# A change to a kernel

A Trainium2 kernel in raw Bass. Each change is traced through the code before it is run; then its result is given, and at the end why.

## The inputs

From the reference program:

~~~python
D_MODEL = 1024
BATCH = 1
SEQ = 128
DEPTH = 1
DEC_BATCH = 1
DEC_SEQ = 512
PAST_LEN = 128
GRID_W = 64
N_HEADS = 6
HEAD_DIM = 64
V_DIM = 2 * HEAD_DIM
ATTN_QK_WIDTH = N_HEADS * 2 * HEAD_DIM
ATTN_V_WIDTH = N_HEADS * V_DIM
N_FOURIER_GROUPS = 4
FOURIER_GROUP_DIM = 64
FOURIER_WIDTH = N_FOURIER_GROUPS * FOURIER_GROUP_DIM
IN_WIDTH = 2 * ATTN_QK_WIDTH + ATTN_V_WIDTH + FOURIER_WIDTH + 2 * D_MODEL
N_EXPERTS = 16
CAPACITY_FACTOR = 2
D_FF = 2816
ROPE_THETA = 10000.0
Q_BLOCK = 128
EPS = 1e-6
SUBLN_EPS = 1e-5
N_MOD = 6
kernel_name = 'hybrid_diffusion_diffattn_fnet_ec'
_drawn_inputs = setup_inputs
def setup_inputs(seed: int = 0) -> dict:
    key = jax.random.key(seed)
    ks = jax.random.split(key, 32)
    f32 = jnp.float32
    nrm = lambda k, shape, s: jax.random.normal(k, shape, f32) * s
    return {
        'x_prompt': nrm(ks[0], (BATCH, SEQ, D_MODEL), 1.0),
        'x_sample': nrm(ks[1], (DEC_BATCH, DEC_SEQ, D_MODEL), 1.0),
        'c': nrm(ks[2], (DEC_BATCH, D_MODEL), 1.0),
        'cache_k': nrm(ks[3], (DEC_BATCH, DEPTH, N_HEADS, PAST_LEN, 2 * HEAD_DIM), 1.0),
        'cache_v': nrm(ks[4], (DEC_BATCH, DEPTH, N_HEADS, PAST_LEN, V_DIM), 1.0),
        'c_ctx': nrm(ks[5], (D_MODEL,), 1.0),
        'w_mod': nrm(ks[6], (DEPTH, D_MODEL, N_MOD * D_MODEL), 0.5 * D_MODEL ** -0.5),
        'b_mod': nrm(ks[7], (DEPTH, N_MOD * D_MODEL), 0.02),
        'g_pre_mix': 1.0 + nrm(ks[8], (DEPTH, D_MODEL), 0.02),
        'g_post_mix': 1.0 + nrm(ks[9], (DEPTH, D_MODEL), 0.02),
        'g_pre_ffn': 1.0 + nrm(ks[10], (DEPTH, D_MODEL), 0.02),
        'g_post_ffn': 1.0 + nrm(ks[11], (DEPTH, D_MODEL), 0.02),
        'w_in': nrm(ks[12], (DEPTH, D_MODEL, IN_WIDTH), D_MODEL ** -0.5),
        'lam_q1': nrm(ks[13], (DEPTH, HEAD_DIM), 0.1),
        'lam_k1': nrm(ks[14], (DEPTH, HEAD_DIM), 0.1),
        'lam_q2': nrm(ks[15], (DEPTH, HEAD_DIM), 0.1),
        'lam_k2': nrm(ks[16], (DEPTH, HEAD_DIM), 0.1),
        'g_subln': 1.0 + nrm(ks[17], (DEPTH, V_DIM), 0.02),
        'w_proj_attn': nrm(ks[18], (DEPTH, ATTN_V_WIDTH, D_MODEL), ATTN_V_WIDTH ** -0.5),
        'w_proj_fourier': nrm(ks[19], (DEPTH, FOURIER_WIDTH, D_MODEL), FOURIER_WIDTH ** -0.5),
        'w_out': nrm(ks[20], (DEPTH, D_MODEL, D_MODEL), D_MODEL ** -0.5),
        'w_router': nrm(ks[21], (DEPTH, D_MODEL, N_EXPERTS), D_MODEL ** -0.5),
        'w_gate': nrm(ks[22], (DEPTH, N_EXPERTS, D_MODEL, D_FF), D_MODEL ** -0.5),
        'w_up': nrm(ks[23], (DEPTH, N_EXPERTS, D_MODEL, D_FF), D_MODEL ** -0.5),
        'w_down': nrm(ks[24], (DEPTH, N_EXPERTS, D_FF, D_MODEL), D_FF ** -0.5),
    }
def setup_inputs(seed=0):
    import zlib
    import numpy as np
    out = dict(_drawn_inputs(seed))
    spreads = {}
    factors = {'g_post_ffn': 8.0, 'lam_k1': 2.902, 'lam_k2': 2.874, 'g_subln': 3.295}
    for name, (base, spread) in spreads.items():
        noise = np.random.default_rng([zlib.crc32(name.encode()), seed]).standard_normal(out[name].shape)
        drawn = base * np.exp(spread * noise) if base else spread * noise
        out[name] = __import__('jax').numpy.asarray(drawn.astype(out[name].dtype))
    for name, factor in factors.items():
        out[name] = (out[name] * factor).astype(out[name].dtype)
    return out
~~~

## The kernel

This version passes the check below. Parts that the changes do not touch are left out, as marked.

~~~python
from contextlib import ExitStack
import math
import numpy as np
import concourse.bass as bass
from concourse import mybir
F32 = mybir.dt.float32
F32R = mybir.dt.float32r
U32 = mybir.dt.uint32
I32 = mybir.dt.int32
ALU = mybir.AluOpType
ACT = mybir.ActivationFunctionType
AXX = mybir.AxisListType.X
P = 128
D = 1024
KD = D // P
LAT = 512
CTX = 128
TOK = LAT + CTX
NT = TOK // P
NL = LAT // P
H = 6
DH = 64
# ... lines 23 to 29 left out
E_ = 16
# ... lines 31 to 35 left out
CL = 2 * LAT // E_
CC = 2 * CTX // E_
CT = CL + CC
NMOD = 6
NMB = 6
NB = (NMOD * D - NMB * 512) // P
NH = NB // 2
# ... lines 43 to 48 left out
CP = 96
# ... lines 50 to 52 left out
def constants():
    tok = np.arange(LAT)
    half = DH // 4
    fr = 10000.0 ** (-np.arange(half) / half)
    ang = np.stack([np.outer(tok // GRID_W, fr), np.outer(tok % GRID_W, fr)], 1)
    cos = np.repeat(np.cos(ang)[:, :, None, :], 2, 2)
    sin = np.stack([-np.sin(ang), np.sin(ang)], 2)
    rope = np.stack([cos.reshape(LAT, DH), sin.reshape(LAT, DH)], 1)
    def dft(n):
        a = 2 * np.pi * (np.outer(np.arange(n), np.arange(n)) % n) / n
        return np.cos(a), np.sin(a)
    def seq(n):
        c, s = dft(n)
        return np.stack([c, s], 1) / math.sqrt(n * FD)
    c, s = dft(FD)
    chan = np.concatenate([np.kron(np.eye(2), c), np.kron(np.eye(2), -s)], 1)
# ... lines 69 to 76 stand in the diff
        return np.asarray(v, dtype=np.float32).reshape(-1, P).T
    parts = [np.eye(P, dtype=np.float32)]
    parts += [col(i[n]) for n in ("b_mod", "g_pre_mix", "g_post_mix", "g_pre_ffn", "g_post_ffn", "c", "c_ctx", "g_subln")]
    return np.concatenate(parts, 1)
def lam_rows(i):
    lam = np.concatenate([np.asarray(i[n])[0] for n in ("lam_q1", "lam_k1", "lam_q2", "lam_k2")])
    return np.tile(lam, (P, 1))
def router_blocks(w_router):
    return np.asarray(w_router)[0].reshape(KD, P, E_).transpose(1, 0, 2).reshape(P, KD * E_)
# ... lines 86 to 117 left out
def modulation_rows(w_mod):
    rows = np.asarray(w_mod)[0][:, NMB * 512:].T.reshape(NH, 2, P, D).transpose(0, 2, 1, 3)
    return np.ascontiguousarray(rows).reshape(NH, P, 2 * D)
def condition_rows(i):
    rows = np.concatenate([np.asarray(i["c"]).reshape(-1), np.asarray(i["c_ctx"]).reshape(-1)])
    return np.tile(rows, (P, 1))
def program(nc, a, o):
# ... lines 125 to 127 left out
    with ExitStack() as ctx:
        def at(name, off, shape, dt=F32):
            return nc.alloc_sbuf_tensor_at(name, shape, dt, offset=SB0 + off)
        def sem(name):
            return ctx.enter_context(nc.semaphore(name))
        ps = ctx.enter_context(nc.psum_tensor("ps", [P, 8, 512], F32))
        xn_dram = nc.dram_tensor("xn_dram", [4 * TOK, 256], F32)
        ysum_dram = nc.dram_tensor("ysum_dram", [TOK, D], F32)
        x1_dram = nc.dram_tensor("x1_dram", [2 * TOK, 512], F32)
        gg_dram = nc.dram_tensor("gg_dram", [2 * KD, P], F32)
        RING = 135168
# ... lines 139 to 145 left out
        x1 = at("x1", RING, [P, NT, D])
# ... lines 147 to 217 left out
        xe = at("xe", E0, [P, 3, 256])
        xs = at("xs", E0 + 47104, [P, 3, 256])
        fG = at("fG", E0 + 11264, [E_, 3, 4, 32])
        yrA, yrB = at("yrA", E0 + 4096, [P, 512]), at("yrB", E0 + 6144, [P, 512])
        xeT = at("xeT", E0 + 8192, [P, KD, CP])
# ... lines 223 to 235 left out
        idx_r, idxR = at("idx_r", E0 + 52032, [CT, 1], I32), at("idxR", E0 + 52064, [CT, E_], I32)
        idx_sB = [at(f"idx_sB{n}", E0 + 51936 + 32 * n, [CC, 1], I32) for n in range(2)]
# ... lines 238 to 250 stand in the diff
            off = S0[0]
            S0[0] += (int(np.prod(shape[1:])) * 4 + 31) // 32 * 32
            return at(name, off, shape, dt)
        par = small("par", [P, 225])
        ident, pT = par[:, 0:P], par[:, P:P + 97]
        w_r = small("w_r", [P, KD, E_])
        modT = small("modT", [P, NMOD * KD, 2])
        A1, A2 = small("A1", [P, 2, KD]), small("A2", [P, 2, KD])
# ... lines 259 to 263 left out
        ss2, rs2 = small("ss2", [P, NT]), small("rs2", [P, NT])
# ... lines 265 to 268 left out
        idxT = small("idxT", [P, 3, E_], I32)
        idx_g = [small(f"idx_g{g}", [P, 1], I32) for g in range(3)]
        assert SB0 + S0[0] <= 229344, S0[0]
        G_PRE_MIX, G_POST_MIX, G_PRE_FFN, G_POST_FFN, C_COL = 48, 56, 64, 72, 80
        SH1, SC1, GT1, SH2, SC2, GT2 = (KD * i for i in range(NMOD))
# ... lines 274 to 305 left out
        y_done, y_used, x1_ready, x1_sq, x1_T = (
            sem(n) for n in ("y_done", "y_used", "x1_ready", "x1_sq", "x1_T"))
        h2_a, h2_v, lg_done, lneg_ready, lexp_ready, aff_ready, affT_done, affT_used = (
            sem(n) for n in ("h2_a", "h2_v", "lg_done", "lneg_ready", "lexp_ready", "aff_ready", "affT_done", "affT_used"))
        x2_stored = [sem(f"x2_stored{i}") for i in range(2)]
# ... lines 311 to 315 left out
        yb_low, yb_high = sem("yb_low"), sem("yb_high")
        w_ld = [sem(f"w_ld{i}") for i in range(RS)]
# ... lines 318 to 326 stand in the diff
        f_sq, f_ready, out_stored, prompt_stored = (sem(n) for n in ("f_sq", "f_ready", "out_stored", "prompt_stored"))
        ctx_summed, ld_f, ld_half = sem("ctx_summed"), sem("ld_f"), sem("ld_half")
# ... lines 329 to 335 left out
        x_mul, x_add = sem("x_mul"), sem("x_add")
        N_M1 = 4
        ROUND = [0, 2, 1, 3] + list(range(4, NMB))
        INP = [FW] + 6 * [HALF]
# ... lines 340 to 347 stand in the diff
            return slab[i] if i < 3 else slab_x if i == 3 else slab_y
        UNITS = [("f", 0, c, t) for t in (0, NL) for c in range(2)]
# ... lines 350 to 358 left out
        QK = [u for u, x in enumerate(UNITS) if x[0] in "qk"]
# ... lines 360 to 428 left out
        def home(t):
            return t if t == NL else NL - 1 - t
# ... lines 431 to 437 left out
        def val(e, per, c):
            return e[0] * per + (e[1] * per + c)
# ... lines 440 to 463 left out
        def weights(x):
# ... lines 465 to 467 left out
            m, half = pair_of[x]
# ... lines 469 to 497 left out
        def _(sp):
            sp.dma_start(par[:, :], a["small"]).then_inc(ld_par, 16)
            for t in TILES:
                src = a["x_prompt"][0] if t == NL else a["x_sample"][0, t * P:(t + 1) * P]
                sp.dma_start(x1[:, home(t), :], src).then_inc(ld_x[t], 16)
# ... lines 503 to 578 left out
            for t in LATE:
                src = a["x_prompt"][0] if t == NL else a["x_sample"][0, t * P:(t + 1) * P]
                sp.dma_start(x1[:, home(t), :], src).then_inc(ld_x[t], 16)
# ... lines 582 to 588 left out
            for n, pair in enumerate(PAIR_W):
                kind, e, G, k = pair[0]
                if n == 2:
                    sp.wait_ge(mg_ev, KD)
                    sp.dma_start(order[:, :], a["order"]).then_inc(ld_order, 16)
# ... lines 594 to 605 stand in the diff
                if n == 4 * PAIRS:
                    sp.wait_ge(gg_stored, 16)
                    rows = gg_dram[0:KD, :].rearrange("(o k) p -> o (k p)", o=1)
                    sp.dma_start(gg_l[:, :], rows.to_broadcast([P, D])).then_inc(gg_loaded, 16)
# ... lines 610 to 618 left out
                if n == RS - 1:
                    sp.wait_ge(y_used, NT)
# ... lines 621 to 633 left out
        def _(pool):
# ... lines 635 to 661 left out
            for g in range(NG):
                pool.wait_ge(o_mean, g + 1)
                n = len(GROUPS[g])
                link(pool.tensor_scalar(o_rs[:, g, 0:n], o_rs[:, g, 0:n], 1.0 / (2 * DH), SUB_EPS, ALU.mult, ALU.add))
                pool.tensor_tensor(o_rs[:, g, 0:n], o_rs[:, g, 0:n], mhalf[:, :].to_broadcast([P, n]),
                                   ALU.pow).then_inc(o_rstd, 1)
            def gather(g, done):
                rows = xn_dram[0:4 * LAT, :] if g < 2 else xn_dram[:, :]
                pool.indirect_dma_start(xe[:, g, :], None, rows,
                                        bass.IndirectOffsetOnAxis(ap=idx_g[g][:, :], axis=0)).then_inc(done, 16)
            def residual_stored(t):
# ... lines 673 to 678 stand in the diff
                rstd(rs2[:, i:i + 1], ss2[:, i:i + 1], D, EPS).then_inc(row_rs, 1)
                pool.wait_ge(xq_ready, i + 1)
                dst = xn_dram[4 * t * P:4 * (t + 1) * P, :].rearrange("(p x) d -> p (x d)", x=4)
                pool.dma_start(dst, xq[i % 2][:, :]).then_inc(x2_stored[i % 2], 16)
# ... lines 683 to 690 stand in the diff
            def scatter():
                pool.indirect_dma_start(ysum_dram[:, :], bass.IndirectOffsetOnAxis(ap=idx_r[:, :], axis=0), yr[0:CT, :], None,
                                        compute_op=ALU.add).then_inc(scattered, 16)
# ... lines 694 to 700 stand in the diff
            first_rows(1)
            pool.wait_ge(tab_set, 1)
            pool.wait_ge(gg_set, 1)
            pool.dma_start(gg_dram[:, :], ggT[:, :]).then_inc(gg_stored, 16)
            with pool.Fori(0, E_ - 2) as e:
                pool.wait_ge(xs_ready, e + 2)
# ... lines 707 to 713 stand in the diff
                pool.wait_ge(scattered, e * 16 + NT * 16)
                pool.sem_inc(pool_turn, 1)
# ... lines 716 to 769 left out
        def _(pe):
            def mm(out, lhsT, rhs, first, last, **kw):
                return pe.matmul(out, lhsT, rhs, start=first, stop=last, **kw)
# ... lines 773 to 949 left out
            def gate_piece(n):
                m, j, x, k = PIECES[n]
                half, s = 6 * m + 2 * j + x, 2 * m + j
# ... lines 953 to 1016 left out
            def out_proj(i, s0, s1):
                t = LATE[i]
                if s0 == 0:
                    if i == 0:
                        pe.wait_ge(gg_ev, 4)
                        pe.wait_ge(mg_ev, KD - 1)
                    if i >= 2:
                        pe.wait_ge(y_used, i if t == NL else i - 1)
                for s in range(s0, s1):
                    n, k = divmod(s, KD)
                    if i == 0 and n == 0:
                        pe.wait_ge(m_lo, k + 1)
                        pe.wait_ge(wo_lo_ready, k + 1)
                    out = ps[:, y_bank(i) + n, :]
                    hi, lo = mT_hi[:, t, k, :], mT_lo[:, k, t * P:(t + 1) * P]
                    mm(out, hi, wo_hi[:, k, n * 512:(n + 1) * 512], k == 0, False)
                    mm(out, lo, wo_hi[:, k, n * 512:(n + 1) * 512], False, False)
                    last = mm(out, hi, wo_lo[:, k, n * 512:(n + 1) * 512], False, k == KD - 1)
                if s1 == 2 * KD:
                    last.then_inc(y_done, 1)
# ... lines 1037 to 1045 left out
            def router(i):
                pe.wait_ge(h2_a, i + 1)
                pe.wait_ge(h2_v, i + 1)
                if i >= 1:
                    pe.wait_ge(lneg_ready, i)
                for k in range(KD):
                    last = mm(ps[:, 6, 0:E_], h2T[i % 2][:, k, :], w_g[:, cond(LATE[i]), k, :], k == 0, k == KD - 1)
                last.then_inc(lg_done, 1)
            def aff_T(i):
# ... lines 1055 to 1059 left out
                pe.transpose(dst, aff[i % 2][:, :], ident).then_inc(affT_done, 1)
            out_proj(0, 0, 16)
            out_proj(1, 0, 8)
            x1_T_(0)
            pe.wait_ge(wr_ready, 1)
            mm(ps[:, 6, 64:64 + 2 * E_], one[:, :].to_broadcast([P, P]),
               s_part[:, :, :].rearrange("p c e -> p (c e)"), True, True).then_inc(shift_done, 1)
            out_proj(1, 8, 16)
            out_proj(2, 0, 8)
            x1_T_(1)
            out_proj(2, 8, 10)
            router(0)
            out_proj(2, 10, 16)
            out_proj(3, 0, 8)
# ... lines 1074 to 1098 stand in the diff
            x1_T_(3)
            a0_rows(0)
            a0_rows(1)
            out_proj(4, 0, 2)
            aff_T(1)
            a0_rows(2)
            router(3)
            out_proj(4, 2, 5)
# ... lines 1107 to 1117 stand in the diff
            def tables_T():
                pe.transpose(ps[0:2 * KD, 4, 256:256 + P], GG2[:, :, :].rearrange("p c k -> p (c k)"), ident)
# ... lines 1120 to 1129 left out
            def gate_up(e, G):
                n = 2 * GW[G]
                for k in range(KD):
                    if k == 0 and G == 0:
                        pe.wait_ge(x_add, val(e, 2, 3))
                    if k == 0 and G == 2:
                        pe.wait_ge(hid_ready, val(e, NGRP, 1))
                    elif k == 0 and not is_first(e):
                        pe.wait_ge(hid_ready, val(e, NGRP, 0 if G == 0 else -1))
# ... lines 1139 to 1144 left out
            def down(e, G):
                pe.wait_ge(hidT_ready, val(e, NGRP, G + 1))
                if G == 0 and not is_first(e):
                    pe.wait_ge(yr_ready, val(e, 2, 0))
# ... lines 1149 to 1174 left out
            def first_part(G, ks, groups):
                n = 2 * GW[G]
                for k in ks:
                    w = arrived(("gu", 0, G, k))
                    for g in groups:
                        for x in range(4):
                            last = mm(ps[32 * x:32 * x + 32, group_bank(G) + g, 0:n], xeT[:, k, 32 * g:32 * g + 32],
                                      w[:, x * n:(x + 1) * n], k == 0, k == KD - 1)
                    if 2 in groups:
                        last.then_inc(w_used, 1)
            def context_rows():
                pe.wait_ge(tab_ready, 1)
                rows_T(3, 2).then_inc(tabT_done, 1)
# ... lines 1188 to 1214 stand in the diff
                    first_gate_up()
                else:
# ... lines 1217 to 1225 left out
        def _(act):
# ... lines 1227 to 1230 left out
            for t in TILES:
                act.wait_ge(ld_x[t], 16)
                act.activation(xn[:, t, :], x1[:, home(t), :], ACT.Square, accum_out=ssx[:, t:t + 1]).then_inc(row_sq, 1)
            def mod_copy(i):
# ... lines 1235 to 1238 left out
                act.activation(mrow[:, :], ps[:, 6 + i % 2, :], ACT.Copy).then_inc(mrow_ready, 1)
            def x_raw(k):
                act.wait_ge(xT_lat, k + 1)
                act.activation(hT[:, k, 0:LAT], ps[:, k % 4, :], ACT.Copy).then_inc(h_odd, 1)
# ... lines 1243 to 1248 left out
            for b in range(2):
                act.wait_ge(xT_ctx, b + 1)
                act.activation(hT[:, 4 * b:4 * b + 4, LAT:TOK], ps[:, b, :].rearrange("p (k t) -> p k t", k=4),
                               ACT.Copy).then_inc(h_odd, 1)
            def modulated(k, c, c0, c1):
                return act.activation(hT[:, k, c0:c1], hT[:, k, c0:c1], ACT.Identity, bias=modT[:, SH1 + k, c:c + 1],
                                      scale=A1[:, c, k:k + 1])
# ... lines 1256 to 1265 left out
            def in_high(n, piece):
# ... lines 1267 to 1272 left out
                act.activation(in_hi[n % 2][:, k:k + 2, :], in_slab[n % 2][:, k:k + 2, :], ACT.Copy).then_inc(high_ready, 1)
            def fourier_out(u):
                c0, c1 = (0, LAT) if u < 2 else (LAT, TOK)
                act.wait_ge(z_done, u + 1)
                act.activation(fT[:, u % 2, c0:c1], ps[:, bank(u), 0:c1 - c0], ACT.Copy).then_inc(z_act, 1)
            act.wait_ge(h_even, 9)
            act.wait_ge(h_odd, 11)
            for t in range(NT):
# ... lines 1281 to 1286 left out
                act.activation(hT_hi[:, :, t * P:(t + 1) * P], hT[:, :, t * P:(t + 1) * P], ACT.Copy).then_inc(hh_ready, 1)
# ... lines 1288 to 1295 left out
            def t_copy(j):
                act.wait_ge(t_done, j + 1)
                b = ps[:, 4 + j % 2, 0:HALF].rearrange("p (h t) -> p h t", h=3)
                kind, _, half, t = UNITS[QK[j]]
                h0 = 3 * half
                if kind == "q":
                    act.activation(qT[:, h0:h0 + 3, t * P:(t + 1) * P], b, ACT.Copy, scale=DH ** -0.5).then_inc(t_ev, 1)
                else:
                    act.activation(kT[:, h0:h0 + 3, P + t * P:2 * P + t * P], b, ACT.Copy).then_inc(t_ev, 1)
# ... lines 1305 to 1382 left out
            def half_tanh(n):
# ... lines 1384 to 1391 left out
                act.activation(buf[:, x * HT:(x + 1) * HT], ps[:, 5 + n % 3, 0:HT], ACT.Tanh, scale=0.5).then_inc(sig_done, 1)
# ... lines 1393 to 1413 left out
            for h in range(H):
                act.activation(oT_hi[:, h, :], oT[:, h, :], ACT.Copy).then_inc(high_ready, 1)
# ... lines 1416 to 1418 left out
            def scale_rows():
# ... lines 1420 to 1422 left out
                for b in range(4):
                    act.activation(ggrow[:, b // 2, (b % 2) * 512:(b % 2 + 1) * 512], ps[:, 4 + b, :],
                                   ACT.Copy).then_inc(gg_ev, 1)
            def merged_high(m):
                act.wait_ge(mg_ev, m + 1)
                act.wait_ge(gate_done, 6 * KD)
                act.activation(mT_hi[:, :, m, :], mT[:, m, :].rearrange("p (t c) -> p t c", c=P), ACT.Copy).then_inc(m_hi, 1)
            def out_high(k):
                act.wait_ge(ld_wo, 16)
                act.activation(wo_hi[:, k, :], wo_sb[:, k, :], ACT.Copy).then_inc(wo_hi_ready, 1)
# ... lines 1433 to 1441 left out
            def y_square(i):
                act.wait_ge(y_done, i + 1)
# ... lines 1444 to 1450 left out
            def quarters(i):
                act.wait_ge(row_rs, residual_rs(i))
                if i >= 2:
                    act.wait_ge(x2_stored[i % 2], 16 * (i // 2))
                dst = xq[i % 2][:, :].rearrange("p (x f c) -> p f x c", x=4, f=KD)
                src = x1[:, home(LATE[i]), :].rearrange("p (f x c) -> p f x c", f=KD, x=4)
                act.activation(dst, src, ACT.Copy, scale=rs2[:, i:i + 1]).then_inc(xq_ready, 1)
            def h2_high(i):
# ... lines 1459 to 1461 left out
                act.activation(h2T[i % 2][:, 4:KD, :], ps[:, 5, :].rearrange("p (k t) -> p k t", k=4), ACT.Copy).then_inc(h2_a, 1)
            def l_exp(i):
                act.wait_ge(lneg_ready, i + 1)
                if i >= 2:
                    act.wait_ge(affT_done, i - 1)
                    act.wait_ge(a0_ready, i - 1)
# ... lines 1468 to 1478 left out
            x1_square(3)
            l_exp(2)
# ... lines 1481 to 1495 stand in the diff
            quarters(4)
            l_exp(4)
            def silu(e, G):
                act.wait_ge(w_used, used_up("gu", e, G))
                if G > 0 or not is_first(e):
                    act.wait_ge(hid_ready, val(e, NGRP, G))
                b = group_bank(G)
                act.activation(sil[:, :, 0:GW[G]], ps[:, b:b + 3, 0:GW[G]], ACT.Silu).then_inc(sil_ready, 1)
            def result_out(e):
                act.wait_ge(w_used, used_up("d", e, 2))
                act.wait_ge(scattered, val(e, 16, 16 * NT))
                for n in range(2):
                    last = act.activation(yr[0:CL, 512 * n:512 * n + 512], ps[CL * n:CL * n + CL, 3, :], ACT.Copy,
                                          scale=gA[CL * n:CL * n + CL, bass.ds(number(e), 1)])
                last.then_inc(yr_ready, 1)
                for n in range(2):
                    last = act.activation(yr[CL:CT, 512 * n:512 * n + 512], ps[32 * n:32 * n + CC, 4, :], ACT.Copy,
                                          scale=gB[32 * n:32 * n + CC, bass.ds(number(e), 1)])
# ... lines 1514 to 1540 left out
            rows = gg_dram[KD:2 * KD, :].rearrange("(o k) p -> o (k p)", o=1)
            act.dma_start(gg_c[:, :], rows.to_broadcast([P, D])).then_inc(gg_loaded, 16)
# ... lines 1543 to 1549 left out
            act.activation(yb[0:64, :], ps[64:128, 4, :], ACT.Copy).then_inc(yb_low, 1)
# ... lines 1551 to 1555 left out
            act.activation(f_dump[:, 0:512], yrA[:, :], ACT.Square, scale=D ** -0.5, accum_out=ssz[:, 0:1]).then_inc(f_sq, 1)
        @block.vector
        def _(dve):
# ... lines 1559 to 1563 left out
            for t in TILES:
                dve.wait_ge(row_rs, TILES.index(t) + 1)
                dve.tensor_scalar(xn[:, t, :], x1[:, home(t), :], rsx[:, t:t + 1], None, ALU.mult).then_inc(xn_ready, 1)
# ... lines 1567 to 1571 left out
            def mod_sum(i):
# ... lines 1573 to 1575 left out
                dve.tensor_reduce(modT[:, m:m + 4, :], parts[:, :, 0:2, :], AXX, ALU.add).then_inc(mod_summed, 1)
# ... lines 1577 to 1639 left out
            def rotate(j, u):
                kind, n, half, t = UNITS[u]
# ... lines 1642 to 1794 left out
            for m in range(KD):
# ... lines 1796 to 1804 left out
                dve.tensor_tensor(mT[:, m, :], mT[:, m, :], t_pa[:, :], ALU.add).then_inc(mg_ev, 1)
# ... lines 1806 to 1825 left out
            def residual(i):
# ... lines 1827 to 1832 left out
                dve.scalar_tensor_tensor(row[i % 2][:, :], ps[:, b:b + 2, :].rearrange("p b n -> p (b n)"),
                                         rsy[:, i:i + 1], ggrow[:, cond(t), :], ALU.mult, ALU.mult).then_inc(y_used, 1)
                dve.wait_ge(y_used, i + 1)
                dve.tensor_tensor(x1[:, home(t), :], x1[:, home(t), :], row[i % 2][:, :], ALU.add).then_inc(x1_ready, 1)
# ... lines 1837 to 1841 left out
            def l_max(i):
# ... lines 1843 to 1846 left out
                dve.tensor_reduce(lneg[:, i:i + 1], lg[i % 2][:, :], AXX, ALU.max, negate=True).then_inc(lneg_ready, 1)
            def affinity(i):
# ... lines 1849 to 1852 left out
                if i < NL:
                    dve.wait_ge(aff_ready, i + 1)
                    dve.tensor_copy(a0[:, i:i + 1], aff[i % 2][:, 0:1]).then_inc(a0_ready, 1)
            def choose(work, n, c0, r, more):
                v8, i8 = topv[:, c0 + 8 * r:c0 + 8 * r + 8], topi[:, c0 + 8 * r:c0 + 8 * r + 8]
                link(dve.max(v8, work[:, 0:n]))
                link(dve.max_index(i8, v8, work[:, 0:n]))
                if more:
                    link(dve.match_replace(work[:, 0:n], v8, work[:, 0:n], -1.0))
# ... lines 1862 to 1873 left out
            def compare(t, n0, n1, slot, op, within=None):
# ... lines 1875 to 1880 left out
                else:
                    done = dve.scalar_tensor_tensor(out, there, a0[:, t:t + 1], within, op, ALU.mult,
                                                    accum_out=counts5[:, t, slot:slot + 1])
# ... lines 1884 to 1889 left out
            link(dve.memset(counts5[:, :, :], 0.0))
            dve.wait_ge(ld_order, 16)
            dve.wait_ge(a0_spread, 2)
            compare(0, 0, 2, 0, ALU.is_gt)
            compare(0, 0, 1, 3, ALU.is_equal, earlier)
# ... lines 1895 to 1900 stand in the diff
            compare(1, 2, 3, 1, ALU.is_gt)
            compare(2, 0, 2, 4, ALU.is_ge)
            compare(2, 2, 3, 1, ALU.is_gt)
            compare(2, 2, 3, 3, ALU.is_equal, earlier)
            affinity(3)
            dve.wait_ge(a0_spread, 4)
            for t in range(NL):
                compare(t, 3, 4, 2, ALU.is_gt)
            compare(3, 0, 2, 4, ALU.is_ge)
            compare(3, 2, 3, 0, ALU.is_ge)
# ... lines 1911 to 1923 stand in the diff
                dve.tensor_tensor(dst, src, gain_, ALU.mult).then_inc(x_mul, 1)
            def shifted(c, g0, g1):
# ... lines 1926 to 1954 stand in the diff
            link(dve.tensor_copy(work_c[:, :], ps[0:E_, 7, P:2 * P]))
            for r in range(CC // 8):
                choose(work_c, CTX, CL, r, r < CC // 8 - 1)
            for x in range(4):
                for n in range(2):
                    last = dve.tensor_scalar(fG[:, 2, x, CC * n:CC * (n + 1)], topi[:, CL:CT], 4.0, float(4 * LAT + x),
                                             ALU.mult, ALU.add)
            link(last)
            dve.sem_inc(tab_ready, 1)
# ... lines 1964 to 1970 stand in the diff
                    last = dve.tensor_scalar(fG[:, g, x, :], topi[:, 32 * g:32 * g + 32], 4.0, float(x), ALU.mult, ALU.add)
# ... lines 1972 to 1979 stand in the diff
            for n in range(2):
                dve.tensor_scalar(fA[:, n * CL:(n + 1) * CL], topf[:, 0:CL], 2.0, float(n), ALU.mult, ALU.add)
                dve.tensor_scalar(fB[:, n, :], topf[:, CL:CT], 2.0, float(n), ALU.mult, ALU.add)
                dve.tensor_copy(vA[:, n * CL:(n + 1) * CL], topv[:, 0:CL])
            for n in range(4):
                last = dve.tensor_copy(vB[:, 32 * n:32 * n + CC], topv[:, CL:CT])
# ... lines 1986 to 1990 left out
            for n in range(2):
                dve.tensor_scalar(idx_oB[n][:, :], ps[0:CC, 4, (5 + n) * E_ - 1:(5 + n) * E_], -2.0 * LAT, None, ALU.add)
            dve.tensor_copy(ggT[:, :], ps[0:2 * KD, 4, 256:256 + P]).then_inc(gg_set, 1)
            dve.tensor_copy(gA[:, :], ps[:, 4, 2 * E_:3 * E_])
            dve.tensor_copy(idxR[:, :], ps[0:CT, 4, 6 * E_:7 * E_])
# ... lines 1996 to 2009 stand in the diff
                dve.wait_ge(sil_ready, val(e, NGRP, G + 1))
                if G > 0 or not is_first(e):
                    dve.wait_ge(hidT_ready, val(e, NGRP, G))
                n, b = GW[G], group_bank(G)
                dve.tensor_tensor(hid[:, :, 0:n], sil[:, :, 0:n], ps[:, b:b + 3, n:2 * n], ALU.mult).then_inc(hid_ready, 1)
            def turned(e, G):
                dve.wait_ge(hid_ready, val(e, NGRP, G + 1))
                dve.transpose(hidT[G][:, :, :], hid[:, :, 0:GW[G]]).then_inc(hidT_ready, 1)
            def result_sum(e):
                dve.wait_ge(w_used, used_up("d", e, 2))
                dve.tensor_copy(yb[CL:CT, :], ps[CL + 32:CT + 32, 4, :]).then_inc(yb_high, 1)
                dve.wait_ge(yb_high, val(e, 1, 1))
                dve.wait_ge(yb_low, val(e, 1, 1))
                scale = gB[CL:CT, bass.ds(number(e), 1)]
                dve.scalar_tensor_tensor(yr[CL:CT, 0:512], ps[CL:CT, 4, :], scale, yr[CL:CT, 0:512], ALU.mult, ALU.add)
                dve.scalar_tensor_tensor(yr[CL:CT, 512:D], yb[CL:CT, :], scale, yr[CL:CT, 512:D],
                                         ALU.mult, ALU.add).then_inc(yr_ready, 1)
# ... lines 2027 to 2041 left out
            def finish(i):
# ... lines 2043 to 2047 left out
                dve.tensor_tensor(fin[t][:, :], fin[t][:, :], x1[:, home(t), :], ALU.add).then_inc(f_ready, 1)
# ... lines 2049 to 2070 left out
            def both_halves(i, n, m):
# ... lines 2072 to 2074 left out
                dve.scalar_tensor_tensor(rsz[0:2 * m, n:n + 1], ssz[0:2 * m, n:n + 1], EPS, ssw[0:2 * m, n:n + 1],
                                         ALU.add, ALU.add).then_inc(z_sum, 1)
            def finished(i, n, p, z, zg, zx):
                dve.wait_ge(f_rs, NT + i + 1)
                dve.scalar_tensor_tensor(z[0:p, :], zg[0:p, :], rsz[0:p, n:n + 1], zx[0:p, :], ALU.mult,
                                         ALU.add).then_inc(f_ready, 1)
            dve.wait_ge(ctx_summed, 1)
            dve.scalar_tensor_tensor(yrB[0:64, :], ps[0:64, 4, :], gB[0:64, e:e + 1], zfB[:, :], ALU.mult,
                                     ALU.add).then_inc(z_ready, 1)
            dve.wait_ge(z_ready, 1)
            dve.wait_ge(yb_low, E_)
            dve.scalar_tensor_tensor(yrB[0:64, :], yb[0:64, :], gB[0:64, e:e + 1], yrB[0:64, :], ALU.mult, ALU.add).then_inc(z_ready, 1)
# ... lines 2087 to 2091 left out
            dve.scalar_tensor_tensor(yrA[:, :], ps[:, 3, :], gA[:, e:e + 1], zfA[:, :], ALU.mult, ALU.add).then_inc(z_ready, 1)
# ... lines 2093 to 2129 left out
~~~

## The check

Each version is built for the chip and then run in the instruction-level simulator with its race detector on. The run must end, and the outputs must be finite and agree with the reference within bounds. A version can fail by a data race, a semaphore race, a deadlock, NaN or inf, wrong values, a read of memory that it has not written, or a refusal by the build. The simulator fills memory that was never written with NaN and refuses most reads of bytes that still belong to an earlier tile.

## Change 1, to the kernel above

~~~diff
--- before.py
+++ after.py
@@ -69,8 +69,11 @@
     rope = rope.reshape(NL, P, 2 * DH).transpose(1, 0, 2)
     long = seq(LAT)
     half = np.concatenate([long[:, 0, 0:HC], long[:, 1, 0:HS]], 1).reshape(NL, P, HC + HS).transpose(1, 0, 2)
-    earlier = np.arange(P)[None, :] < np.arange(P)[:, None]
-    order = np.concatenate([np.tile(np.arange(CL), (P, 1)), earlier], 1)
+    p = np.arange(P)
+    earlier = p[None, :] < p[:, None]
+    rows = np.stack([np.stack([4 * p, np.full(P, 4 * P * t)], 1) for t in range(NL)] + [np.tile([1, 0], (P, 1))], 1)
+    quarter = np.where(p[:, None] == 0, p[None, :] // 32, 0)
+    order = np.concatenate([np.tile(np.arange(CL), (P, 1)), earlier, rows.reshape(P, -1), quarter], 1)
     return {"rope": rope, "dftl": half, "dftc": seq(CTX), "chan": chan, "order": order}
 def small_columns(i):
     def col(v):
@@ -238,13 +241,15 @@
         work = at("work", 131072, [E_, LAT])
         topv = at("topv", 133120, [E_, CT])
         topi = at("topi", 133440, [E_, CT], U32)
-        order = at("order", 106496, [P, CL + P])
+        NR = 2 * (NL + 1)
+        order = at("order", 106496, [P, CL + P + NR + P])
         places, earlier = order[:, 0:CL], order[:, CL:CL + P]
-        a0, rank = at("a0", 107264, [P, NL]), at("rank", 107296, [P, NL])
-        counts5 = at("counts5", 107328, [P, NL, 5])
-        onehot = at("onehot", 107424, [P, NL, CL])
-        chosen = at("chosen", 108448, [P, 512])
-        compared = at("compared", 108448, [P, 20 * P], mybir.dt.bfloat16)
+        a0, rank = at("a0", 107840, [P, NL]), at("rank", 107872, [P, NL])
+        counts5 = at("counts5", 107904, [P, NL, 5])
+        onehot = at("onehot", 108000, [P, NL, CL], mybir.dt.bfloat16)
+        row_numbers = at("row_numbers", 108512, [P, NR + P], mybir.dt.bfloat16)
+        compared = at("compared", 108800, [P, 20 * P], mybir.dt.bfloat16)
+        xs_first = at("xs_first", 108800, [P, 2, 256])
         topf = at("topf", E0 + 49792, [E_, CT])
         S0 = [E0 + 53248]
         def small(name, shape, dt=F32):
@@ -318,9 +323,9 @@
         w_last_ld = [sem(f"w_last_ld{i}") for i in range(len(LAST_AT))]
         idxg_set, idxs_set, gathered, scattered = (
             sem(n) for n in ("idxg_set", "idxs_set", "gathered", "scattered"))
-        ld_order, a0_ready, a0_spread, counted, onehot_ready = (
-            sem(n) for n in ("ld_order", "a0_ready", "a0_spread", "counted", "onehot_ready"))
-        first_chosen, chosen_copied, first_T = sem("first_chosen"), sem("chosen_copied"), sem("first_T")
+        first_gathered, first_turned = sem("first_gathered"), sem("first_turned")
+        ld_order, a0_ready, a0_spread, counted, onehot_ready, first_places = (
+            sem(n) for n in ("ld_order", "a0_ready", "a0_spread", "counted", "onehot_ready", "first_places"))
         pool_turn = sem("pool_turn")
         xs_ready, sil_ready, hid_ready, yr_ready = (
             sem(n) for n in ("xs_ready", "sil_ready", "hid_ready", "yr_ready"))
@@ -340,8 +345,8 @@
         N_SPLIT = 4 * 6
         FLOW = [("mod", i) for i in range(N_M1)]
         FLOW += [("in", 0), ("in", 1), ("mod", 4), ("half", 0), ("half", 1), ("in", 2), ("mod", 5), ("in", 3), ("half", 2),
-                 ("half", 3), ("in", 4), ("half", 4), ("half", 5), ("in", 5), ("half", 6), ("in", 6)]
-        FLOW += [("half", h) for h in range(7, NH)]
+                 ("half", 3), ("in", 4), ("half", 4), ("half", 5), ("in", 5), ("half", 6), ("half", 7), ("in", 6)]
+        FLOW += [("half", h) for h in range(8, NH)]
         def slab_of(kind, i):
             if kind == "in":
                 return f_slab if i == 0 else in_slab[i % 2]
@@ -594,12 +599,13 @@
                     sp.wait_ge(y_done, 4)
                 if n == 3:
                     sp.wait_ge(y_done, NT)
+                    sp.wait_ge(first_gathered, 32)
                 if n == 6:
                     sp.wait_ge(x2_stored[1], 16 * (NT // 2))
                     sp.wait_ge(x1_sq, NL)
                     sp.wait_ge(lg_done, NL)
                 if n == RS - 1:
-                    sp.wait_ge(first_T, 1)
+                    sp.wait_ge(x_add, 2)
                     sp.wait_ge(x1_sq, NT)
                     sp.wait_ge(x2_stored[0], 16 * ((NT + 1) // 2))
                     sp.wait_ge(lexp_ready, NT)
@@ -673,6 +679,12 @@
                 dst = x1_dram[2 * t * P:2 * (t + 1) * P, :].rearrange("(p n) d -> p (n d)", n=2)
                 pool.dma_start(dst, x1[:, home(t), :]).then_inc(x1_stored, 16)
             for i, t in enumerate(LATE):
+                if t == NL:
+                    for x in range(2):
+                        pool.wait_ge(x2_stored[x], 32)
+                    pool.wait_ge(idxg_set, 2)
+                    gather(0, first_gathered)
+                    gather(1, first_gathered)
                 pool.wait_ge(row_sq, NT + i + 1)
                 rstd(rsy[:, i:i + 1], ssy[:, i:i + 1], D, EPS).then_inc(row_rs, 1)
                 pool.wait_ge(x1_sq, i + 1)
@@ -683,8 +695,7 @@
                 if t < NL:
                     residual_stored(t)
             pool.wait_ge(x2_stored[0], 16 * ((NT + 1) // 2))
-            pool.wait_ge(x2_stored[1], 16 * (NT // 2))
-            pool.wait_ge(idxg_set, 1)
+            pool.wait_ge(idxg_set, 3)
             gather(2, gathered)
             residual_stored(NL)
             pool.wait_ge(tab_set, 1)
@@ -694,7 +705,7 @@
             def first_rows(e):
                 for g in range(3):
                     pool.tensor_copy(idx_g[g][:, :], idxT[:, g, e:e + 1]).then_inc(idxg_set, 1)
-                pool.wait_ge(idxg_set, 3 * e + 1)
+                pool.wait_ge(idxg_set, 3 * e + 3)
                 for g in range(3):
                     gather(g, gathered)
             pool.wait_ge(xs_ready, 1)
@@ -707,7 +718,7 @@
                 pool.sem_inc(pool_turn, 1)
                 for g in range(3):
                     pool.tensor_copy(idx_g[g][:, :], idxT[:, g, bass.ds(e + 2, 1)]).then_inc(idxg_set, 1)
-                pool.wait_ge(idxg_set, e * 3 + 7)
+                pool.wait_ge(idxg_set, e * 3 + 9)
                 pool.sem_inc(pool_turn, 1)
                 for g in range(3):
                     gather(g, gathered)
@@ -1074,25 +1085,21 @@
             x1_T_(2)
             out_proj(3, 8, 16)
             def a0_rows(t):
+                if t == 0:
+                    pe.wait_ge(y_used, NL)
                 if t == 3:
                     pe.wait_ge(h2_a, NL)
-                if t == 0:
-                    pe.wait_ge(y_used, NL)
                 pe.wait_ge(a0_ready, t + 1)
                 pe.transpose(a0_row(t), a0[:, t:t + 1].to_broadcast([P, P]), ident).then_inc(a0_spread, 1)
-            def choose_first():
+            def first_rows_of():
                 pe.wait_ge(onehot_ready, 1)
-                for t in range(NL):
-                    for x in range(4):
-                        half, g = divmod(x, 2)
-                        last = mm(ps[32 * x:32 * x + 32, 1, :], onehot[:, t, 32 * g:32 * g + 32],
-                                  x1[:, home(t), 512 * half:512 * half + 512], t == 0, t == NL - 1)
-                last.then_inc(first_chosen, 1)
-            def first_turn():
-                pe.wait_ge(chosen_copied, 1)
-                for c in range(4):
-                    last = pe.transpose(ps[:, 2 - c // 2 * 2, c % 2 * P:(c % 2 + 1) * P], chosen[:, c * P:(c + 1) * P], ident)
-                last.then_inc(first_T, 1)
+                for g in range(2):
+                    for t in range(NL + 1):
+                        for x in range(4):
+                            chosen = onehot[:, t, 32 * g:32 * g + 32] if t < NL else row_numbers[:, NR + 32 * x:NR + 32 * x + 32]
+                            last = mm(ps[32 * x:32 * x + 32, 1, 2 * g:2 * g + 2], chosen, row_numbers[:, 2 * t:2 * t + 2],
+                                      t == 0, t == NL)
+                last.then_inc(first_places, 1)
             router(1)
             aff_T(0)
             router(2)
@@ -1107,11 +1114,9 @@
             aff_T(2)
             a0_rows(3)
             aff_T(3)
-            out_proj(4, 5, 8)
-            choose_first()
-            out_proj(4, 8, 11)
-            first_turn()
-            out_proj(4, 11, 16)
+            out_proj(4, 5, 10)
+            first_rows_of()
+            out_proj(4, 10, 16)
             def rows_T(bank_, g):
                 return pe.transpose(ps[:, bank_, g * E_:(g + 1) * E_], fG[:, g, :, :].rearrange("e x j -> e (x j)"),
                                     par[0:E_, 0:E_])
@@ -1188,27 +1193,29 @@
             def latent_rows():
                 pe.wait_ge(tab_ready, 2)
                 for g in range(2):
-                    last = rows_T(7, g)
+                    last = rows_T(3, g)
                 last.then_inc(tabT_done, 1)
             def first_gate_up():
+                pe.wait_ge(x_add, 1)
+                first_part(0, range(2), (0,))
                 pe.wait_ge(x_add, 2)
-                first_part(0, range(3), (0, 1))
+                first_part(0, range(2), (1,))
                 x1_T_(NT - 1)
+                first_part(0, range(2, 3), (0, 1))
+                router(NT - 1)
                 first_part(0, range(3, 4), (0, 1))
-                router(NT - 1)
-                first_part(0, range(4, 5), (0, 1))
                 aff_T(NT - 1)
-                first_part(0, range(5, 7), (0, 1))
+                first_part(0, range(4, 6), (0, 1))
                 context_rows()
-                first_part(0, range(7, KD), (0, 1))
-                first_part(1, range(3), (0, 1))
-                latent_rows()
-                first_part(1, range(3, 4), (0, 1))
+                first_part(0, range(6, KD), (0, 1))
+                first_part(1, range(5), (0, 1))
                 pe.wait_ge(x_add, 3)
                 first_part(0, range(KD), (2,))
+                for k in range(KD):
+                    first_part(1, (k,), (2,) if k < 5 else (0, 1, 2))
+                    if k == 4:
+                        latent_rows()
                 tables_T()
-                for k in range(KD):
-                    first_part(1, (k,), (2,) if k < 4 else (0, 1, 2))
                 pe.wait_ge(tab_set, 1)
             def multiply_expert(e):
                 if is_first(e):
@@ -1481,15 +1488,6 @@
             h2_high(3)
             quarters(3)
             l_exp(3)
-            act.wait_ge(first_chosen, 1)
-            act.activation(chosen[:, :], ps[:, 1, :], ACT.Copy).then_inc(chosen_copied, 1)
-            act.wait_ge(first_T, 1)
-            for c in range(2):
-                for half in range(2):
-                    k, n = 4 * half + 2 + c, c * P + CL * half
-                    last = act.activation(xeT[:, k, 0:CL], ps[:, 0, n:n + CL], ACT.Identity,
-                                          bias=modT[:, SH2 + k, 0:1], scale=A2[:, 0, k:k + 1])
-            last.then_inc(x_add, 1)
             y_square(4)
             x1_square(4)
             h2_high(4)
@@ -1895,6 +1893,7 @@
             compare(1, 0, 1, 4, ALU.is_ge)
             compare(1, 1, 2, 0, ALU.is_gt)
             compare(1, 1, 2, 3, ALU.is_equal, earlier)
+            dve.tensor_copy(row_numbers[:, :], order[:, CL + P:CL + P + NR + P])
             l_max(3)
             dve.wait_ge(a0_spread, 3)
             compare(0, 2, 3, 1, ALU.is_gt)
@@ -1911,13 +1910,15 @@
             link(compare(3, 3, 4, 3, ALU.is_equal, earlier))
             dve.tensor_reduce(rank[:, :], counts5[:, :, :], AXX, ALU.add).then_inc(counted, 1)
             dve.wait_ge(counted, 1)
-            for t in range(NL):
-                last = dve.tensor_scalar(onehot[:, t, :], places, rank[:, t:t + 1], rs2[:, t:t + 1], ALU.is_equal, ALU.mult)
-            last.then_inc(onehot_ready, 1)
+            dve.tensor_tensor(onehot[:, :, :], places.unsqueeze(1).to_broadcast([P, NL, CL]),
+                              rank[:, :].unsqueeze(2).to_broadcast([P, NL, CL]), ALU.is_equal).then_inc(onehot_ready, 1)
+            dve.wait_ge(first_places, 1)
+            for g in range(2):
+                dve.tensor_reduce(idx_g[g][:, :], ps[:, 1, 2 * g:2 * g + 2], AXX, ALU.add).then_inc(idxg_set, 1)
             dve.wait_ge(affT_done, NL)
             dve.tensor_copy(work[:, :], ps[0:E_, 7, :]).then_inc(affT_used, 1)
             dve.wait_ge(affT_used, 1)
-            def scaled(c, g0, g1):
+            def scaled(c, g0, g1, xs=xs):
                 src = xs[:, g0:g1, :].rearrange("p g (f j) -> p f g j", f=KD)
                 dst = xeT[:, :, 32 * g0:32 * g1].rearrange("p f (g j) -> p f g j", j=32)
                 gain_ = A2[:, c, :].unsqueeze(2).unsqueeze(3).to_broadcast([P, KD, g1 - g0, 32])
@@ -1926,29 +1927,28 @@
                 dst = xeT[:, :, 32 * g0:32 * g1]
                 shift = modT[:, SH2:SH2 + KD, c:c + 1].to_broadcast([P, KD, 32 * (g1 - g0)])
                 dve.tensor_tensor(dst, dst, shift, ALU.add).then_inc(x_add, 1)
-            def first_latents():
-                dve.wait_ge(first_T, 1)
-                for c in range(2):
-                    for half in range(2):
-                        k, n = 4 * half + c, c * P + CL * half
-                        last = dve.tensor_scalar(xeT[:, k, 0:CL], ps[:, 2, n:n + CL], A2[:, 0, k:k + 1],
-                                                 modT[:, SH2 + k, 0:1], ALU.mult, ALU.add)
-                last.then_inc(x_add, 1)
+            def first_latents(g):
+                dve.wait_ge(first_gathered, 32 if g else 16)
+                dve.transpose(xs_first[:, g, :], xe[:, g, :]).then_inc(first_turned, 1)
+                dve.wait_ge(first_turned, g + 1)
+                if g == 0:
+                    dve.wait_ge(y_done, NT)
+                scaled(0, g, g + 1, xs_first)
+                dve.wait_ge(x_mul, g + 1)
+                shifted(0, g, g + 1)
             def first_context():
                 dve.wait_ge(gathered, 16)
                 dve.transpose(xs[:, 2, :], xe[:, 2, :]).then_inc(xs_ready, 1)
                 dve.wait_ge(xs_ready, 1)
                 scaled(1, 2, 3)
-                dve.wait_ge(x_mul, 1)
+                dve.wait_ge(x_mul, 3)
                 shifted(1, 2, 3)
-            for r in range(3):
-                choose(work, LAT, 0, r, True)
-            first_latents()
-            for r in range(3, 5):
-                choose(work, LAT, 0, r, True)
+            choose(work, LAT, 0, 0, True)
+            for g in range(2):
+                first_latents(g)
             residual(NT - 1)
             h2_low(NT - 1)
-            choose(work, LAT, 0, 5, True)
+            choose(work, LAT, 0, 1, True)
             l_max(NT - 1)
             affinity(NT - 1)
             dve.wait_ge(affT_done, NT)
@@ -1964,7 +1964,10 @@
             dve.wait_ge(tabT_done, 1)
             dve.tensor_copy(idx_g[2][:, :], ps[:, 3, 2 * E_:2 * E_ + 1]).then_inc(idxg_set, 1)
             dve.tensor_copy(idxT[:, 2, :], ps[:, 3, 2 * E_:3 * E_])
-            for r in range(6, CL // 8):
+            for r in range(2, 5):
+                choose(work, LAT, 0, r, True)
+            first_context()
+            for r in range(5, CL // 8):
                 choose(work, LAT, 0, r, r < CL // 8 - 1)
             for g in range(2):
                 for x in range(4):
@@ -1972,8 +1975,7 @@
             link(last)
             dve.sem_inc(tab_ready, 1)
             dve.wait_ge(tabT_done, 2)
-            dve.tensor_copy(idxT[:, 0:2, :], ps[:, 7, 0:2 * E_].rearrange("p (g e) -> p g e", g=2))
-            first_context()
+            dve.tensor_copy(idxT[:, 0:2, :], ps[:, 3, 0:2 * E_].rearrange("p (g e) -> p g e", g=2))
             dve.tensor_copy(topf[:, 0:CL], topi[:, 0:CL])
             link(dve.tensor_scalar(topf[:, CL:CT], topi[:, CL:CT], float(LAT), None, ALU.add))
             link(dve.memset(vB[:, :], 0.0))
@@ -1996,14 +1998,14 @@
             dve.tensor_copy(gB[:, :], ps[:, 4, 3 * E_:4 * E_]).then_inc(tab_set, 1)
             def tokens_scaled(e):
                 dve.wait_ge(gathered, val(e, 48, 16))
-                dve.wait_ge(x_mul, val(e, 2, -1))
+                dve.wait_ge(x_mul, val(e, 2, 1))
                 dve.transpose(xs[:, :, :].rearrange("p g d -> p (g d)"), xe[:, :, :].rearrange("p g d -> p (g d)")).then_inc(
                     xs_ready, 1)
                 dve.wait_ge(xs_ready, val(e, 1, 1))
                 scaled(0, 0, 2)
                 scaled(1, 2, 3)
             def tokens_shifted(e):
-                dve.wait_ge(x_mul, val(e, 2, 1))
+                dve.wait_ge(x_mul, val(e, 2, 3))
                 shifted(0, 0, 2)
                 shifted(1, 2, 3)
             def gated(e, G):
~~~

### Trace

1. Hunks in order.
- `constants`: the `order` table gains ten row columns and 128 quarter columns.
- SBUF map: wider `order`, moved `a0`, `rank` and `counts5`, bf16 `onehot`, new `row_numbers` and `xs_first`; `chosen` goes.
- Semaphores: new `first_gathered`, `first_turned`, `first_places`; three old ones go.
- `FLOW`: `("half", 7)` moves ahead of `("in", 6)`.
- SP: slab 3 also waits `first_gathered` 32; slab `RS - 1` waits `x_add` 2 instead of `first_T`.
- Pool: two early gathers before the context tile; `idxg_set` thresholds rise by 2.
- PE: `first_rows_of` in bank 1; `first_gate_up` reordered; `latent_rows` in bank 3.
- ACT: the chosen-row copies go.
- DVE: `row_numbers` copy, bf16 one-hot, `idx_g` reduces, gathered `first_latents`, earlier `first_context`, `x_mul` thresholds up by 2.

2. Space, in bytes per partition. `order` is (64+128+10+128)·4 = 1320, so 106496 to 107816, below `a0` at 107840. `a0` ends 107856, `rank` 107888, `counts5` (80) 107984, `onehot` (4·64·2 = 512) 108512. `row_numbers` (138·2 = 276) ends 108788, below 108800. `compared` covers 108800 to 113920, and `xs_first` (2048) lies inside it. `xs_first` is written by DVE after `dve.wait_ge(counted, 1)`, which follows every compare. No overlap is live.

3. Are the bf16 numbers exact? `4 * p` reaches 508 = 127·4, the tile bases are 0, 512, 1024, 1536, and the quarters are 0 to 3. All fit an 8-bit significand. One-hot values are 0 or 1. `order` is loaded before `ld_order` 16 is waited, and the copy to `row_numbers` precedes `counted` and `onehot_ready`, so PE reads written bytes.

4. Do the places come out right? For g = 0, x = 2: t = 0..3 adds (4p, 512t) for the token of each place; t = 4 uses the lhsT columns `NR + 64 : NR + 96`, value 2 on partition 0 only, against [1, 0]. Columns 0 and 1 of partition 64+j then sum to 4·token + 2, which equals the later `fG` formula. The sum is formed by `tensor_reduce` from PSUM into an I32 tile; the Trainium skill does not say that such an output is refused. Each quadrant's group for g = 0 ends before g = 1 starts in bank 1, so clearing its bits harms nothing.

5. `idxg_set` counts. DVE gives 1 and 2 from the reduces, 3 from `idx_g[2]`. `first_rows(1)` adds three to 6 and waits 3·1+3 = 6. The loop at e = 0 reaches 9 and waits 9; the last trip, e = 13, waits 48. These agree. `x_mul` is 1, 2 from the latents and 3 from the context; expert 1 waits 3, then after two more 5. `x_add` is still 3 after expert 0, so `val(e, 2, 3)` holds.

6. Could the new waits form a cycle? Pool at the context tile waits `x2_stored[0]` and `[1]` at 32; i = 0, 2 and i = 1, 3 supply them. Then `idxg_set` 2 needs `first_places`, which PE gives after ten steps of `out_proj(4)`. ACT no longer stops for the choice before `y_square(4)`. SP's slab 3 needs `first_gathered` 32, and nothing printed before it on that chain needs slab 3. `first_latents(0)` waits `y_done` NT, given by PE before it waits `x_add` 1. No cycle shows.

7. Bank 3 for the latent rows: the context columns 32:48 are read before `tab_ready` 2, and PE waits `tab_ready` 2 before writing columns 0:32. The `tabT_done` 2 wait then orders the DVE read. `work_c` leaves bank 7 before `tab_ready` 1. DVE then runs `first_context`, whose `x_add` 3 precedes the third-group products, so a bank-7 accumulator there meets no pending read.

8. Is `first_gathered` sound? Pool issues
`gather(0, first_gathered)`
`gather(1, first_gathered)`
back to back, with nothing between them. Each ends in `.then_inc(done, 16)`. DVE reads with `dve.wait_ge(first_gathered, 32 if g else 16)`. For g = 1 the value 32 is the full sum of both, so it is exact. For g = 0 the value is 16 while both transfers are in flight. The Trainium skill's DMA page states that the 16 of a DMA issued from GpSimd comes as one increment from each of 16 engines that finish independently, and that when two DMAs in flight share a semaphore, a wait can pass before the earlier one has fully landed. Here 15 increments of gather 0 and one of gather 1 make 16 with part of `xe[:, 0, :]` missing.

9. Could an ordering close it? Both gathers come from the Pool queue, but the same page says that issue on one queue does not order completion across the 16 engines. DVE's first wait is the only line ahead of `dve.transpose(xs_first[:, g, :], xe[:, g, :])` at g = 0 that concerns the gathers; `y_done` is waited after the transpose and says nothing of DMA. SP's wait of 32 holds only SP's own DMAs, from slab 3 on. Nothing makes Pool hold gather 1 until gather 0 has landed. The question stays open, and is the fault.

10. Compare the uses of `gathered`. `first_context` waits 16 with only gather 2 outstanding, because Pool waits `xs_ready` 1 before `first_rows(1)` issues more. `tokens_scaled` for expert 1 waits 64 = 16 + 48, the full total. `x2_stored` is split by parity, and its second store needs `xq_ready` after an ACT wait for the first. The partial wait on two outstanding transfers appears only at `first_gathered`.

11. Remaining places. Overwriting `idx_g[0]` in `first_rows(1)` follows `xs_ready` 1, hence `first_gathered` 32. What lies under `xe` before the early gathers, and under `xeT`, is set in omitted lines, so that is not judged. Slab `RS - 1` waits `x_add` 2, after both `xs_first` reads. `w_used` is incremented in `first_part(1, …)` with group 2, for k = 0 to 7, eight times in all. The `FLOW` consumers are mostly omitted.

12. Weighing: arithmetic, space, counts and the printed banks hold. The wait for 16 on `first_gathered` can be met by a mixture of two gathers' increments on any schedule, because both are always issued without a wait between. That would be a semaphore race first, with the read of `xe[:, 0, :]` as its consequence. A builder objection to the integer-output reduce is a lesser possibility.

Verdict before the run: it fails with a semaphore race (chance of passing: 12 in 100).

### Result

The version was refused by the build.

~~~text
ValueError: Not accumulating in float32! This might be a precision bug. Fix or silence `with nc.allow_low_precision(reason=...):`
  line 2129, in kernel: program(nc, aps, outs)
  line 1555, in program: @block.vector
  line 1917, in _: dve.tensor_reduce(idx_g[g][:, :], ps[:, 1, 2 * g:2 * g + 2], AXX, ALU.add).then_inc(idxg_set, 1)
~~~

## Trying a fix

The build stops at line 1917: `dve.tensor_reduce(idx_g[g][:, :], ps[:, 1, 2 * g:2 * g + 2], AXX, ALU.add)` is an add reduction whose output is I32, and the message demands an accumulation in float32. Step 4 noticed the integer output and accepted it; the line is new in the change. The repair tried here is to sum in F32 and convert afterwards. `rank` is F32, and its last reader is the one-hot whose `onehot_ready` PE awaits before `first_places`, so two of its columns can hold the sums; a linked reduce and two copies finish the job. No other printed reduce of the change writes integers. The build never reached step 8's wait. Recounted, the value 16 on `first_gathered` can be 15 increments of gather 0 and one of gather 1, so that known slip is mended with it by waiting for the total, 32.

~~~diff
--- before.py
+++ after.py
@@ -1914,6 +1914,7 @@
                               rank[:, :].unsqueeze(2).to_broadcast([P, NL, CL]), ALU.is_equal).then_inc(onehot_ready, 1)
             dve.wait_ge(first_places, 1)
+            link(dve.tensor_reduce(rank[:, 0:2], ps[:, 1, 0:4].rearrange("p (g n) -> p g n", g=2), AXX, ALU.add))
             for g in range(2):
-                dve.tensor_reduce(idx_g[g][:, :], ps[:, 1, 2 * g:2 * g + 2], AXX, ALU.add).then_inc(idxg_set, 1)
+                dve.tensor_copy(idx_g[g][:, :], rank[:, g:g + 1]).then_inc(idxg_set, 1)
             dve.wait_ge(affT_done, NL)
             dve.tensor_copy(work[:, :], ps[0:E_, 7, :]).then_inc(affT_used, 1)
@@ -1929,5 +1930,5 @@
                 dve.tensor_tensor(dst, dst, shift, ALU.add).then_inc(x_add, 1)
             def first_latents(g):
-                dve.wait_ge(first_gathered, 32 if g else 16)
+                dve.wait_ge(first_gathered, 32)
                 dve.transpose(xs_first[:, g, :], xe[:, g, :]).then_inc(first_turned, 1)
                 dve.wait_ge(first_turned, g + 1)
~~~

The sums reach at most 2047, exact in F32 and in the conversion, and `idxg_set` still gains two. `link` orders the copies after the reduce as it does the compares above. Both gathers are issued before DVE needs 32, so the fuller wait adds no cycle. No space is added. The remaining risk is a fault that the refused build hid: bytes under `xe`, now written earlier, or the moved `("half", 7)`, both resting on omitted lines. Chance of passing: 62 in 100.

The patched version passed the check.

The run confirms that an F32 reduce followed by copies passes the build and the check; it was not run on a chip. The patch cures the fault for the check. It also holds group 0 until gather 1 has landed, more order than the race needs, and gives up that overlap; a semaphore for each gather would keep it. No run tested the wait alone, so its hunk is not proven.

## Why change 1 failed

The rule is the builder's own, and the message is its source: a `tensor_reduce` that adds must accumulate into float32 unless `allow_low_precision` stands around it. In the printed code before the change no adding reduce wrote `idx_g`. The printed ones wrote `rank` and `modT`, both F32, and the printed writes of `idx_g`, `idxT` and `idxR` were `tensor_copy`. The reduced sums are exact small integers, so the refused form concerned precision in general and not these values.

On a chip. The build refuses this version, so no program exists and nothing reaches a chip.

The trace in hindsight. Step 4 reached the line and passed it without a rule that allows such an output. That is closing on the absence of a rule, while the check's list of failures names "a refusal by the build". The I32 declaration of `idx_g` and `ALU.add` in a reduce were both printed. Step 12 then ranked the objection last, although a refusal by the build comes before any run, and so the verdict named the wrong failure.

Steps 8 to 10 argue a second fault from the code, and the DMA page supports it. The patched version does not have it, since both groups wait for the full total. No run shows this fault alone: the build stopped first, and the passing run had both hunks.

Step 12's "on any schedule" claims too much if it is read as certain: the mixture is possible, not certain. Step 11 counts eight increments of `w_used` in `first_part(1, …)`, which is right, but leaves out the eight more that G = 0 adds through `first_part(0, range(KD), (2,))`.

To carry over. When a change adds a `tensor_reduce` with `ALU.add`, look up the declared dtype of its output; where it is not float32, as the I32 here, expect the build to refuse it before any race can show, unless `allow_low_precision` stands around it.
